# A change to a kernel

A Trainium2 kernel in raw Bass. Each change is traced through the code before it is run; then its result is given, and at the end why.

## The inputs

From the reference program:

~~~python
D_MODEL = 1024
BATCH = 1
SEQ = 1024
DEPTH = 1
DEC_BATCH = 8
DEC_SEQ = 4
PAST_LEN = 8192
PAGE_SIZE = 128
MLA_HEADS = 8
Q_RANK = 384
KV_RANK = 256
NOPE_DIM = 64
ROPE_DIM = 32
V_DIM = 64
ROPE_THETA = 10000.0
SOFTMAX_SCALE = (NOPE_DIM + ROPE_DIM) ** -0.5
Q_BLOCK = 128
RWKV_HEADS = 8
RWKV_HEAD = 64
RWKV_DIM = RWKV_HEADS * RWKV_HEAD
W_LORA = 64
A_LORA = 64
G_LORA = 128
SHIFT_DIM = 3 * RWKV_DIM + W_LORA + A_LORA + G_LORA
GN_EPS = 64e-5
IN_DIM = Q_RANK + KV_RANK + ROPE_DIM + SHIFT_DIM + 2 * D_MODEL
IN_SPLITS = (Q_RANK, Q_RANK + KV_RANK, Q_RANK + KV_RANK + ROPE_DIM, Q_RANK + KV_RANK + ROPE_DIM + SHIFT_DIM)
RWKV_SPLITS = (RWKV_DIM, 2 * RWKV_DIM, 3 * RWKV_DIM, 3 * RWKV_DIM + W_LORA, 3 * RWKV_DIM + W_LORA + A_LORA)
FFN_DIM = 2816
PLE_DIM = 256
NORM_EPS = 1e-6
kernel_name = "mla_rwkv7_gated_macaron_decode_step"
~~~

The reference program's inputs, by name, type and shape:

~~~text
x_prompt: float32 [1, 1024, 1024]
x_sample: float32 [8, 4, 1024]
p_prompt: float32 [1, 1, 1024, 256]
p_sample: float32 [1, 8, 4, 256]
cache_ckv: float32 [1, 640, 128, 256]
cache_kpe: float32 [1, 640, 128, 32]
state_wkv: float32 [1, 8, 8, 64, 64]
state_shift: float32 [1, 8, 1792]
page_table: int32 [8, 64]
ffn1_pre_g: float32 [1, 1024]
ffn1_wg: float32 [1, 1024, 2816]
ffn1_wu: float32 [1, 1024, 2816]
ffn1_wd: float32 [1, 2816, 1024]
ffn1_post_g: float32 [1, 1024]
mix_pre_g: float32 [1, 1024]
w_in: float32 [1, 1024, 4512]
q_norm_g: float32 [1, 384]
w_uq: float32 [1, 384, 768]
kv_norm_g: float32 [1, 256]
w_uk: float32 [1, 256, 8, 64]
w_uv: float32 [1, 256, 8, 64]
w_oa: float32 [1, 512, 1024]
rwkv_mu: float32 [1, 1792]
rwkv_w0: float32 [1, 512]
rwkv_w_up: float32 [1, 64, 512]
rwkv_a0: float32 [1, 512]
rwkv_a_up: float32 [1, 64, 512]
rwkv_g_up: float32 [1, 128, 512]
rwkv_k_k: float32 [1, 512]
rwkv_k_a: float32 [1, 512]
rwkv_r_k: float32 [1, 8, 64]
rwkv_ln_w: float32 [1, 512]
rwkv_ln_b: float32 [1, 512]
w_ob: float32 [1, 512, 1024]
w_out: float32 [1, 1024, 1024]
mix_post_g: float32 [1, 1024]
ffn2_pre_g: float32 [1, 1024]
ffn2_wg: float32 [1, 1024, 2816]
ffn2_wu: float32 [1, 1024, 2816]
ffn2_wd: float32 [1, 2816, 1024]
ffn2_post_g: float32 [1, 1024]
ple_pre_g: float32 [1, 1024]
w_ple_gate: float32 [1, 1024, 1024]
w_ple_proj: float32 [1, 256, 1024]
ple_post_g: float32 [1, 1024]
~~~

## The kernel

This version passes the check below. Parts that the changes do not touch are left out, as marked.

~~~python
from contextlib import ExitStack
import numpy as np
import concourse.bass as bass
from concourse import mybir
F32 = mybir.dt.float32
F32R = mybir.dt.float32r
I32 = mybir.dt.int32
ALU = mybir.AluOpType
ACT = mybir.ActivationFunctionType
AX = mybir.AxisListType
P = 128
D_MODEL, SEQ, DEC_BATCH, DEC_SEQ = 1024, 1024, 8, 4
# ... lines 13 to 19 left out
MLA_HEADS, Q_RANK, KV_RANK, NOPE, ROPE, V_DIM = 8, 384, 256, 64, 32, 64
# ... lines 21 to 88 left out
class Norm:
# ... lines 90 to 99 left out
    def act_squares(self, act, x):
        if self.summed:
            return
        for c in range(self.chunks):
            if c == 0:
                act.activation(self.total[:, 0:T], x[:, 0, :], ACT.Square).then_inc(self.sq_ready, 1)
                continue
# ... lines 107 to 130 left out
    def dve_diag(self, dve):
# ... lines 132 to 134 left out
        for a, b in self.SPANS:
            t0, t1 = a // P, -(-b // P)
            shape = [P, t1 - t0, P]
            dve.tensor_tensor(self.diag[:, t0:t1, :],
                              self.env.ident[:, :].rearrange("p (a n) -> p a n", a=1).broadcast_to(shape),
                              self.rs[:, t0:t1].rearrange("p (n a) -> p n a", a=1).broadcast_to(shape),
# ... lines 141 to 161 left out
def gain_split(nc, act, dve, x, g, hi, lo, hi_ready, lo_ready, first_weights, x_in=None):
    for c in range(x.shape[1]):
# ... lines 164 to 169 left out
        if dve is not None:
            dve.wait_ge(hi_ready, c + 1)
            dve.scalar_tensor_tensor(out=lo[:, c, :], in0=x[:, c, :], scalar=g[:, c:c + 1],
                                     in1=hi[:, c, :], op0=ALU.mult, op1=ALU.subtract).then_inc(lo_ready, 1)
def ffn_phase(nc, env, name, x, g_col, wgu, wd, buf, x_src=None, reading=None):
    NS = NF // 2
    LOOP_FROM, LOOP_TO = 3, NS - 1
    with Phase(nc) as ctx:
# ... lines 178 to 186 left out
        after = NextNorm(nc, ctx, name, buf)
# ... lines 188 to 238 left out
        def _(sp):
# ... lines 240 to 247 left out
            def step(s, sv):
                for u in units(s)[1 if sv == 0 else 0:]:
                    load(s, sv, u)
            steps(sp, step)
# ... lines 252 to 260 left out
        def _(act):
# ... lines 262 to 273 left out
            def step(s, sv):
# ... lines 275 to 295 left out
            for s in range(LOOP_FROM):
                step(s, s)
            with act.Fori(0, (LOOP_TO - LOOP_FROM + 1) // 2 - 1) as i:
                for k in range(2):
                    step(i * 2 + (LOOP_FROM + k), LOOP_FROM + k)
            for s in range(LOOP_TO - 1, NS + 1):
                step(s, s)
        @block.vector
        def _(dve):
# ... lines 305 to 340 left out
            def step(s, sv):
# ... lines 342 to 377 left out
            for s in range(LOOP_FROM):
                step(s, s)
            with dve.Fori(0, (LOOP_TO - LOOP_FROM + 1) // 2 - 1) as i:
                for k in range(2):
                    step(i * 2 + (LOOP_FROM + k), LOOP_FROM + k)
            for s in range(LOOP_TO - 1, NS + 1):
                step(s, s)
# ... lines 385 to 388 left out
        def _(pe):
# ... lines 390 to 402 left out
            def step(s, sv):
# ... lines 404 to 423 left out
            steps(pe, step)
class Units:
    def __init__(self, nc, ctx, name, src, cols, per=1):
# ... lines 427 to 432 left out
        self.raw, self.hi, self.lo = sb("raw", F32), sb("hi", F32R), sb("lo", F32R)
# ... lines 434 to 445 left out
    def split_lo(self, dve, i, k):
        dve.wait_ge(self.hi_done, i * 2 + (k + 1))
        dve.tensor_tensor(self.lo[:, k % 2, :], self.raw[:, k % 2, :], self.hi[:, k % 2, :],
# ... lines 449 to 451 left out
    def product(self, pe, out, k, first, chunks, x_hi, x_lo, tokens, x_ready=None):
        for c in range(chunks):
            if x_ready is not None:
                pe.wait_ge(x_ready, c + 1)
            w = slice((first + c) * P, (first + c + 1) * P)
            mm = mm3(pe, out, self.hi[:, k % 2, w], self.lo[:, k % 2, w],
# ... lines 458 to 546 left out
def residual_phase(nc, env, name, x, g_col, coef, res, h_out, buf, stored, summed, last=False):
    with Phase(nc) as ctx:
# ... lines 549 to 577 left out
        def add_old(eng, c, done):
            eng.wait_ge(scaled, c + 1)
            eng.tensor_tensor(x[:, c, :], x[:, c, :], old[:, c, :], ALU.add).then_inc(done, 1)
# ... lines 581 to 600 left out
def pairs(eng, first, last, body):
    for k in range(2):
        body(first, k)
    with eng.Fori(first + 1, last) as i:
# ... lines 605 to 610 left out
def merge_phase(nc, env, x, oa_dram, yb_dram, proj, w_units):
    HC, NI = KC // 2, KC // 2
    with Phase(nc) as ctx:
# ... lines 614 to 632 left out
        def _(sp):
# ... lines 634 to 636 left out
            def step(i, k):
# ... lines 638 to 646 left out
            pairs(sp, 0, NI, step)
# ... lines 648 to 735 left out
        after = NextNorm(nc, ctx, "pl", buf)
# ... lines 737 to 998 left out
def prompt_attention_phase(nc, env, q_t, k_t, v, mask, oa_dram):
    H, NB = MLA_HEADS, SEQ // P
    with Phase(nc) as ctx:
# ... lines 1002 to 1086 left out
        def _(dve):
# ... lines 1088 to 1099 left out
            def normalise(qb):
# ... lines 1101 to 1105 left out
                dve.tensor_tensor(o_tok[:, qb % 2, :].rearrange("p (h v) -> p h v", h=H),
                                  ps_o[:, :].rearrange("p (h v) -> p h v", h=H),
                                  rinv[:, qb, :].rearrange("p (h a) -> p h a", a=1).broadcast_to([P, H, V_DIM]),
# ... lines 1109 to 1146 left out
def sample_attention_phase(nc, env, q_lat, q_pe, cache, page_table, row_number, same_query, new_rows, new_cols,
# ... lines 1148 to 1159 left out
    with Phase(nc) as ctx:
# ... lines 1161 to 1229 left out
        def _(sp):
            for m in range(QUAD):
                sp.dma_start(row_no[m * ROWS:(m + 1) * ROWS, :], row_number[0:ROWS, :]).then_inc(consts_in, 16)
            for dst, src in ((table[:, :], page_table.broadcast_to([P, NB * N_PAGES])),
# ... lines 1234 to 1283 left out
        def _(act):
# ... lines 1285 to 1292 left out
            def body(n, j):
                for t in range(NS):
# ... lines 1295 to 1301 left out
                    if not has_group(n - 1):
                        continue
# ... lines 1304 to 1321 left out
        def _(dve):
# ... lines 1323 to 1329 left out
            dve.tensor_tensor(own_s[0:NQ, :, :], ps_m[0:NQ, 0:T_DEC].rearrange("p (b n) -> p b n", b=NB),
                              mask[:, :].rearrange("p (a n) -> p a n", a=1).broadcast_to([NQ, NB, DEC_SEQ]),
# ... lines 1332 to 1343 left out
            def softmax(n, j, t):
# ... lines 1345 to 1358 left out
                if t == 1:
# ... lines 1360 to 1364 left out
                    dve.tensor_copy(top4[:, :, :], top[:, :].rearrange("p (a n) -> p a n", a=1)
                                    .broadcast_to([1, QUAD, NQ])).then_inc(max4, 1)
# ... lines 1367 to 1399 left out
            dve.tensor_tensor(acc[:, :, :], acc[:, :, :], inv[:, :].rearrange("p (n a) -> p n a", a=1)
                              .broadcast_to([P, NB, KV_RANK]), ALU.mult).then_inc(scaled, 1)
# ... lines 1402 to 1405 left out
            for half in range(2):
                r = slice(half * V_DIM, (half + 1) * V_DIM)
                ins = dve.tensor_copy(o_t[r, :, :], ps_s[r, half, 0:4 * T_DEC].rearrange("p (c t) -> p c t", c=4))
# ... lines 1409 to 1564 left out
                .then_inc(last_in, 16)
            sp.wait_ge(last_in, 16)
            sp.dma_start(new_shift, last[:, :, :]).then_inc(stored, 16)
            sp.wait_ge(stored, 16)
        @block.vector
        def _(dve):
            for n in range(2):
                dve.memset(padded[:, n, 0:1], 0.0).then_inc(zeroed, 1)
            dve.wait_ge(zeroed, 2)
            dve.wait_ge(loaded, 16 * 7)
            shift_mix(nc, dve, dve, padded[:, 0, :], diff, lw, mu[:, 0:1], (diffed, mixed), 0)
            shift_mix(nc, dve, dve, padded[:, 1, :], diff, lg, mu[:, 1:2], (diffed, mixed), 1)
        @block.scalar
        def _(act):
            act.wait_ge(mixed, 2)
            act.activation(lw[0:64, :], lw[0:64, :], ACT.Tanh).then_inc(acted, 1)
            act.wait_ge(mixed, 4)
            act.activation(lg[:, :], lg[:, :], ACT.Sigmoid).then_inc(acted, 1)
def rwkv_phase(nc, env, masks, lw, lg, proj, shift, params, lora_w, not_start, state_in, yb_dram,
               wkv_prompt, wkv_sample):
    LEVELS, GT, BANKS, HB = 4, 3, 7, P // 2
    HALVES = [slice(0, HB), slice(HB, P)]
    HEADS = [slice(0, 64), slice(64, P)]
    NI, GC = NPAIR * GT, GT * P
    WIDTH = [GC, GC, 2 * P + T_DEC]
    SAMPLE = 2 * P
    with Phase(nc) as ctx:
        def sb(n, shape):
            return ctx.enter_context(nc.sbuf_tensor(f"rw_{n}", shape, F32))
        def sem(n):
            return ctx.enter_context(nc.semaphore(f"rw_{n}"))
        starts, lora, par = sb("starts", [P, T]), sb("lora", [P, 3, RWKV_DIM]), sb("par", [P, NPAIR, N_PAR])
        padded = sb("padded", [P, GT, 3, 1 + GC])
        k, r, kk, kk2 = (sb(n, [P, GC]) for n in ("k", "r", "kk", "kk2"))
        sg, cum, e_r, to_end = (sb(n, [P, GC]) for n in ("sg", "cum", "e_r", "to_end"))
        a_in, gate, rk = sb("a_in", [P, GC]), sb("gate", [P, GC]), sb("rk", [P, GC])
        ar = sb("ar", [P, GT, GT, 2, P])
        bt, kt, bh, kh, v = (sb(n, [P, GT, GC]) for n in ("bt", "kt", "bh", "kh", "v"))
        g_out, bonus = sb("g_out", [P, 4, GC]), sb("bonus", [P, 4, GC])
        e_c = sb("e_c", [P, GT, 16])
        y, y_sq, y_inv = sb("y", [P, 2, GC]), sb("y_sq", [P, GC]), sb("y_inv", [P, GC])
        tok = sb("tok", [P, GT, 5, P])
        prod = sb("prod", [P, GT, 2, 4, HB])
        xx = sb("xx", [P, GT, 4, HB])
        step = sb("step", [P, GT, 2, HB])
        gh = sb("gh", [P, GT, 2, P])
        rg, y_in = sb("rg", [P, GT, P]), sb("y_in", [P, GT, P])
        b_exp, k_exp = sb("b_exp", [P, 16, P]), sb("k_exp", [P, 16, P])
        decay, trans, add = (sb(n, [P, 16, 64]) for n in ("decay", "trans", "add"))
        s, s_none = sb("s", [P, 2, 64]), sb("s_none", [P, 64])
        s0, s1 = sb("s0", [P, DEC_BATCH, 64]), sb("s1", [P, DEC_BATCH, 64])
        ps = ctx.enter_context(nc.psum_tensor("rw_ps", [P, 8, 512], F32))
        consts_in, zeroed, s0_in = sem("consts_in"), sem("zeroed"), sem("s0_in")
        loaded = [sem(f"loaded{g}") for g in range(GT)]
        done, by_act, by_dve = sem("done"), sem("by_act"), sem("by_dve")
        expanded, seeded, decayed, rg_done = (sem(n) for n in ("expanded", "seeded", "decayed", "rg_done"))
        k_diffed, k_mixed, r_diffed, r_mixed, v_diffed, v_mixed = (sem(n) for n in
            ("k_diffed", "k_mixed", "r_diffed", "r_mixed", "v_diffed", "v_mixed"))
        kk_done, squared, logged, rooted = (sem(n) for n in ("kk_done", "squared", "logged", "rooted"))
        scanned, ended, cum_read, exped = sem("scanned"), sem("ended"), sem("cum_read"), sem("exped")
        gate_done, kp_done, rk_done, kn_done, bb_done, a_ready = (sem(n) for n in
            ("gate_done", "kp_done", "rk_done", "kn_done", "bb_done", "a_ready"))
        kh_done, bh_done = sem("kh_done"), sem("bh_done")
        y_squared, y_rooted, y_scaled, affine, with_bonus, gated = (sem(n) for n in
            ("y_squared", "y_rooted", "y_scaled", "affine", "with_bonus", "gated"))
        y_stored = [sem("y_stored0"), sem("y_stored1")]
        s_stored = sem("s_stored")
        block = ctx.enter_context(nc.Block())
        strict4, level_mask, chunk_mask, seeds, ident_half = masks
        def halves(t):
            return 1 if t % NTILE == NTILE - 1 else 2
        def halves_to(t):
            return 2 * (t + 1) - (t + 1) // NTILE
        def pieces_to(i):
            return i + 1 + (i + 1) // GT
        def tiles_of(i):
            return range(i * GT, (i + 1) * GT)
        def start_of(i):
            g = tiles_of(i)
            first = [("turn", t, 0) for t in g]
# ... lines 1645 to 1651 stand in the diff
            rest = [("rgy", t, a) for t in g for a in range(halves(t))]
            return rest + [("trans", t, 0) for t in g] + [("add", t, 0) for t in g]
        def chain_of(i):
            chain = []
            for t in tiles_of(i):
                n = 1 if t % NTILE == NTILE - 1 else P // CHUNK
                chain += [("chain", t, c) for c in range(n)] + [("y", t, 0)]
            return chain
        AHEAD = ("w", "a", "mix_k", "scan", "g", "sq", "mix_r", "norm", "exp", "mix_v", "root", "kp", "kt", "rksum",
                 "ar_r", "kn", "ar_a")
        AFTER = ("mean", "ysq", "var", "yroot", "yscale", "ygate")
        def ahead_of(i):
            return [(kind, i, 0) for kind in AHEAD] if i < NI else []
        def after_of(i):
            return [(kind, i, 0) for kind in AFTER] if 0 <= i < NI else []
        def spread_of(i):
            return [("spread", t, 0) for t in tiles_of(i)]
        def merged(x, more):
            out = []
            for n, item in enumerate(x):
                out += [item] + more[n * len(more) // len(x):(n + 1) * len(more) // len(x)]
            return out
        jobs = ahead_of(0)
        for i in range(NI):
            beside = merged(ahead_of(i + 1), after_of(i - 2)) if i + 1 < NI else after_of(i - 2)
            now = merged(start_of(i), chain_of(i - 1)) if i else start_of(i)
            jobs += merged(now, spread_of(i) + beside) + rest_of(i)
        jobs += merged(chain_of(NI - 1), after_of(NI - 2)) + after_of(NI - 1)
        NO_PE = ("mix_k", "scan", "sq", "mix_r", "exp", "mix_v", "root", "kp", "kt", "ar_r", "kn", "ar_a", "ysq",
                 "yroot", "yscale", "ygate", "spread", "seed")
        pe_jobs = [job for job in jobs if job[0] not in NO_PE]
        index = {job: n for n, job in enumerate(pe_jobs)}
        turns = [job for job in pe_jobs if job[0] != "y"]
        bank_of = {job: m % BANKS for m, job in enumerate(turns)}
        before = {job: turns[m - BANKS] if m >= BANKS else None for m, job in enumerate(turns)}
        bank_of.update({job: BANKS for job in pe_jobs if job[0] == "y"})
        by = {"turn": by_act, "nv": by_act, "rgy": by_act, "add": by_act, "gh": by_act, "w": by_act, "a": by_act, "g": by_act,
              "var": by_act}
        out_by = {job: by.get(job[0], by_dve) for job in pe_jobs}
        emptied, counts = {}, {by_act.num: 0, by_dve.num: 0}
        for job in pe_jobs:
            counts[out_by[job].num] += 1
            emptied[job] = counts[out_by[job].num]
        def wait_out(eng, job):
            eng.wait_ge(out_by[job], emptied[job])
        def wait_done(eng, job):
            eng.wait_ge(done, index[job] + 1)
        def own(t):
            return t % GT
        def slot(t):
            return t // GT % GT
        def chunks(t):
            return DEC_BATCH if t % NTILE == NTILE - 1 else P // CHUNK
        def place(i):
            g = i % GT
            return i // GT, g, WIDTH[g], slice(g * GC, g * GC + WIDTH[g])
        def pieces(g, n, x):
            if g < GT - 1:
                return [(padded[:, g, n, 1:1 + GC], padded[:, g, n, 0:GC], x[:, 0:GC])]
            tail = padded[:, g, n, SAMPLE + 1:SAMPLE + 1 + DEC_BATCH * (DEC_SEQ + 1)]\
                .rearrange("p (b t) -> p b t", t=DEC_SEQ + 1)
            return [(padded[:, g, n, 1:1 + SAMPLE], padded[:, g, n, 0:SAMPLE], x[:, 0:SAMPLE]),
                    (tail[:, :, 1:], tail[:, :, 0:DEC_SEQ],
                     x[:, SAMPLE:SAMPLE + T_DEC].rearrange("p (b t) -> p b t", t=DEC_SEQ))]
        def by_tile(g, x, dst):
            if g < GT - 1:
                return [(ar[:, g, :, dst, :], x[:, 0:GC].rearrange("p (n t) -> p n t", t=P))]
            return [(ar[:, g, 0:2, dst, :], x[:, 0:SAMPLE].rearrange("p (n t) -> p n t", t=P)),
                    (ar[:, g, 2, dst, 0:T_DEC], x[:, SAMPLE:SAMPLE + T_DEC])]
        LOADS = [16, 16, 16 * 7]
        @block.sync
        def _(sp):
            def load(i):
                p, g, _, _ = place(i)
                if i >= GT:
                    sp.wait_ge(k_mixed, pieces_to(i - GT))
                    sp.wait_ge(r_mixed, pieces_to(i - GT))
                    sp.wait_ge(v_mixed, pieces_to(i - GT))
                units = proj[U_RW + p:U_RW + p + 9:4]
                if g == 0:
# ... lines 1732 to 1777 left out
        def _(pool):
# ... lines 1779 to 1785 left out
            pool.tensor_copy(seeds[:, 0, 0:HB:2], ident_half[:, 1:HB:2]).then_inc(zeroed, 1)
            for kind, i, _ in jobs:
                if kind == "scan":
# ... lines 1789 to 1792 left out
                    for lo, hi, c in [(0, GC, CHUNK)] if g < GT - 1 else [(0, SAMPLE, CHUNK), (SAMPLE, w, DEC_SEQ)]:
                        x = cum[:, lo:hi].rearrange("p (n t) -> p n t", t=c)
                        ins = pool.tensor_tensor(to_end[:, lo:hi].rearrange("p (n t) -> p n t", t=c),
                                                 x[:, :, c - 1:c].broadcast_to([P, (hi - lo) // c, c]), x,
# ... lines 1797 to 1826 left out
                elif kind == "spread":
# ... lines 1828 to 1832 left out
                    for dst, col in ((b_exp, 2), (k_exp, 3)):
                        pool.tensor_tensor(dst[:, 4 * o:4 * o + n, :],
                                           tok[:, o, col:col + 1, :].broadcast_to([P, n, P]),
                                           m.rearrange("p (n a) -> p n a", a=1).broadcast_to([P, n, P]),
# ... lines 1837 to 1841 left out
                    pool.tensor_tensor(decay[:, 4 * o:4 * o + n, :],
                                       ident_half.rearrange("p (a n) -> p a n", a=1).broadcast_to([P, n, 64]),
                                       e_c[:, slot(t), c0:c0 + n].rearrange("p (n a) -> p n a", a=1)
                                       .broadcast_to([P, n, 64]), ALU.mult).then_inc(decayed, 1)
        @block.scalar
        def _(act):
            act.wait_ge(consts_in, 16 * 5)
            for job in jobs:
                kind, i, _ = job
# ... lines 1851 to 1887 left out
                if kind in NO_PE or out_by[job] is not by_act:
                    continue
                bank = ps[:, bank_of[job], :]
                wait_done(act, job)
                if kind in ("w", "a", "g", "var"):
# ... lines 1893 to 1909 left out
                    continue
# ... lines 1911 to 1918 left out
                elif kind == "rgy":
                    half = job[2]
                    if t >= GT:
                        wait_out(act, ("y", t - GT, 0))
                    act.wait_ge(rg_done, halves_to(t - 1) + half + 1)
                    dst, src = y_in[:, o, HALVES[half]], bank[:, HB:P]
# ... lines 1925 to 1935 left out
        def _(dve):
# ... lines 1937 to 1940 left out
                dve.wait_ge(loaded[g], LOADS[g] * (p + 1))
                if n < 2:
                    for cur, prev, out in pieces(g, n, x):
                        dve.tensor_tensor(out, prev, cur, ALU.subtract).then_inc(diffed, 1)
                dve.wait_ge(diffed, pieces_to(i))
                for cur, prev, out in pieces(g, n, x):
                    dve.scalar_tensor_tensor(out=out, in0=out, scalar=par[:, p, PAR_MU + n:PAR_MU + n + 1], in1=cur,
                                             op0=ALU.mult, op1=ALU.add).then_inc(mixed, 1)
            for job in jobs:
                kind, i, a = job
                if kind == "seed":
                    o = own(i)
                    wait_out(dve, ("products", i, 1))
                    dve.tensor_tensor(xx[:, o, :, :], xx[:, o, :, :],
                                      ident_half.rearrange("p (a n) -> p a n", a=1).broadcast_to([P, 4, HB]),
                                      ALU.add).then_inc(seeded, 1)
                    continue
                if kind in NO_PE:
                    p, g, w, cols = place(i)
                    if kind == "mix_k":
                        wait(dve, kh_done, i)
                        wait(dve, a_ready, i)
                        mix(i, 1, k[:, :], k_diffed, k_mixed)
                        dve.wait_ge(k_mixed, pieces_to(i))
                        dve.tensor_scalar(kk[:, 0:w], k[:, 0:w], par[:, p, PAR_KK:PAR_KK + 1], None, ALU.mult)\
                            .then_inc(kk_done, 1)
                    elif kind == "scan":
                        wait_out(dve, ("w", i, 0))
                        dve.tensor_tensor_scan(cum[:, 0:w], starts[:, cols], sg[:, 0:w], 0.0, ALU.mult, ALU.add)\
                            .then_inc(scanned, 1)
                    elif kind == "mix_r":
                        mix(i, 0, r[:, :], r_diffed, r_mixed)
                    elif kind == "mix_v":
                        mix(i, 2, v[:, g, :], v_diffed, v_mixed)
                    elif kind == "kp":
                        wait_out(dve, ("a", i, 0))
                        dve.tensor_scalar(gate[:, 0:w], a_in[:, 0:w], -1.0, par[:, p, PAR_KA:PAR_KA + 1],
                                          ALU.add, ALU.mult).then_inc(gate_done, 1)
                        dve.wait_ge(gate_done, i + 1)
                        dve.scalar_tensor_tensor(out=k[:, 0:w], in0=gate[:, 0:w], scalar=1.0, in1=k[:, 0:w],
                                                 op0=ALU.add, op1=ALU.mult).then_inc(kp_done, 1)
                    elif kind == "kt":
                        dve.wait_ge(kp_done, i + 1)
                        dve.wait_ge(exped, i + 1)
                        dve.wait_ge(r_mixed, pieces_to(i))
                        dve.tensor_tensor(kt[:, g, 0:w], k[:, 0:w], cum[:, 0:w], ALU.mult)
                        dve.scalar_tensor_tensor(out=rk[:, 0:w], in0=r[:, 0:w], scalar=par[:, p, PAR_RK:PAR_RK + 1],
                                                 in1=k[:, 0:w], op0=ALU.mult, op1=ALU.mult).then_inc(rk_done, 1)
                    elif kind == "ar_r":
                        for (out, x), (_, e) in zip(by_tile(g, r, 1), by_tile(g, e_r, 1)):
                            dve.tensor_tensor(out, x, e, ALU.mult)
                    elif kind == "kn":
                        dve.wait_ge(rooted, i + 1)
                        dve.tensor_tensor(kk[:, 0:w], kk[:, 0:w], kk2[:, 0:w], ALU.mult).then_inc(kn_done, 1)
                        dve.wait_ge(kn_done, i + 1)
                        dve.tensor_tensor(a_in[:, 0:w], kk[:, 0:w], a_in[:, 0:w], ALU.mult).then_inc(bb_done, 1)
                    elif kind == "ar_a":
                        for (out, x), (_, e) in zip(by_tile(g, kk, 0), by_tile(g, sg, 0)):
                            dve.scalar_tensor_tensor(out=out, in0=x, scalar=-1.0, in1=e, op0=ALU.mult, op1=ALU.mult)
                        dve.wait_ge(bb_done, i + 1)
                        dve.tensor_tensor(bt[:, g, 0:w], a_in[:, 0:w], cum[:, 0:w], ALU.mult).then_inc(a_ready, 1)
                    elif kind == "yscale":
                        dve.wait_ge(y_rooted, i + 1)
                        dve.tensor_tensor(y[:, i % 2, 0:w], y[:, i % 2, 0:w], y_inv[:, 0:w], ALU.mult)\
                            .then_inc(y_scaled, 1)
                    continue
                bank = ps[:, bank_of[job], :]
                if kind in ("norm", "rksum", "mean"):
                    _, g, w, _ = place(i)
                    wait_done(dve, job)
                    if kind == "norm":
                        dve.tensor_scalar(kk2[:, 0:w], bank[:, 0:w], 1e-24, None, ALU.max).then_inc(by_dve, 1)
                    elif kind == "rksum":
                        dve.wait_ge(v_mixed, pieces_to(i))
                        wait(dve, gated, i - 3)
                        dve.tensor_tensor(bonus[:, i % 4, 0:w], bank[:, 0:w], v[:, g, 0:w], ALU.mult)\
                            .then_inc(by_dve, 1)
                    else:
                        dve.scalar_tensor_tensor(out=y[:, i % 2, 0:w], in0=bank[:, 0:w], scalar=-1.0 / 64,
                                                 in1=y[:, i % 2, 0:w], op0=ALU.mult, op1=ALU.add).then_inc(by_dve, 1)
# ... lines 2021 to 2029 stand in the diff
                    dve.tensor_tensor(prod[:, o, a, :, :], bank[:, HB:5 * HB].rearrange("p (m n) -> p m n", m=4),
# ... lines 2031 to 2045 stand in the diff
                    dve.tensor_tensor(rg[:, o, HALVES[a]], bank[:, 0:HB], ar[:, slot(t), o, 1, HALVES[a]], ALU.add)\
                        .then_inc(rg_done, 1)
                elif kind == "trans":
                    n = chunks(t)
                    m = slice(4 * o, 4 * o + n)
                    if t >= GT:
                        wait_done(dve, ("y", t - GT, 0))
                    dve.wait_ge(decayed, t + 1)
                    dve.tensor_tensor(trans[:, m, :], bank[:, 0:n * 64].rearrange("p (a n) -> p a n", a=n),
                                      decay[:, m, :], ALU.add).then_inc(by_dve, 1)
                elif kind == "chain":
                    if a == 0:
                        wait_out(dve, ("add", t, 0))
                    if lt < NTILE - 1:
                        c = lt * (P // CHUNK) + a
                        if c == 1 and t >= NTILE:
                            dve.wait_ge(s_stored, 32 * (t // NTILE))
                        dve.tensor_tensor(s[:, (c + 1) % 2, :], bank[:, 0:64], add[:, 4 * o + a, :], ALU.add)\
                            .then_inc(by_dve, 1)
                    else:
                        dve.tensor_tensor(s1[:, :, :], bank.rearrange("p (a n) -> p a n", n=64),
                                          add[:, 4 * o:4 * o + DEC_BATCH, :], ALU.add).then_inc(by_dve, 1)
                else:
                    w = P if lt < NTILE - 1 else T_DEC
                    wait(dve, y_stored[i % 2], 16 * (i // 2))
                    wait_out(dve, ("rgy", t, halves(t) - 1))
                    dve.tensor_tensor(y[:, i % 2, o * P:o * P + w], bank[:, 0:w], y_in[:, o, 0:w], ALU.add)\
                        .then_inc(by_dve, 1)
        @block.tensor
        def _(pe):
            pe.wait_ge(consts_in, 16 * 5)
            def y_part(t, a):
                bank = ps[:, BANKS, :]
                o, lt = own(t), t % NTILE
                if lt < NTILE - 1:
                    c = lt * (P // CHUNK) + a
                    q = slice(a * CHUNK, (a + 1) * CHUNK)
                    old = s[:, c % 2, :] if c > 0 else s_none[:, :]
                else:
                    q, old = slice(a * DEC_SEQ, (a + 1) * DEC_SEQ), s0[:, a, :]
                for rows in HEADS:
                    mm = pe.matmul(bank[rows, q], old[rows, :], rg[rows, o, q], start=True, stop=True)
                return mm
            for job in pe_jobs:
                kind, i, a = job
                bank = ps[:, bank_of[job], :]
                if kind != "y" and before[job] is not None:
                    wait_out(pe, before[job])
                if kind in ("w", "a", "g", "norm", "rksum", "mean", "var"):
                    p, _, w, cols = place(i)
                    of = slice(p * P, (p + 1) * P)
                    if kind == "w":
                        mm = pe.matmul(bank[:, 0:w], lora[0:64, 0, of], lw[0:64, cols], start=True, stop=True)
                    elif kind == "a":
                        mm = pe.matmul(bank[:, 0:w], lora[64:P, 1, of], lw[64:P, cols], start=True, stop=True)
                    elif kind == "g":
                        mm = pe.matmul(bank[:, 0:w], lora[:, 2, of], lg[:, cols], start=True, stop=True)
                    else:
                        if kind == "norm":
                            pe.wait_ge(squared, i + 1)
                            x = kk2[:, 0:w]
                        elif kind == "rksum":
                            pe.wait_ge(rk_done, i + 1)
                            x = rk[:, 0:w]
                        elif kind == "mean":
                            wait_out(pe, ("y", i * GT + GT - 1, 0))
                            x = y[:, i % 2, 0:w]
                        else:
                            pe.wait_ge(y_squared, i + 1)
                            x = y_sq[:, 0:w]
# ... lines 2116 to 2121 stand in the diff
                    if o == 0:
                        pe.wait_ge(a_ready, t // GT + 1)
                        pe.wait_ge(kh_done, t // GT + 1)
                        pe.wait_ge(bh_done, t // GT + 1)
                        pe.wait_ge(v_mixed, pieces_to(t // GT))
                        pe.wait_ge(zeroed, 10)
                    for m, x in enumerate((ar[:, g, o, 0, :], v[:, g, cols], bh[:, g, cols], kh[:, g, cols])):
                        mm = pe.transpose(bank[:, m * P:(m + 1) * P], x, env.ident[:, :])
                elif kind == "products":
                    rows = HEADS[a]
                    for half in HALVES:
                        tokens = slice(o * P + half.start, o * P + half.stop)
                        pe.matmul(bank[half, 0:HB], ar[rows, g, o, 0, half], bt[rows, g, tokens],
                                  start=True, stop=True)
                    for m, x in enumerate((bt, kt)):
                        for half in HALVES:
# ... lines 2138 to 2162 stand in the diff
                        for half in HALVES:
                            mm = pe.matmul(bank[half, of], prod[half, o, h, 2, :], tok[half, o, 1, of],
# ... lines 2165 to 2171 stand in the diff
                                           tok[half, o, 0:5:4, of], start=True, stop=True)
                elif kind == "rgy":
                    half = HALVES[a]
                    wait_out(pe, ("gh", t, 0))
                    for h, of in enumerate(HEADS):
                        pe.matmul(bank[of, 0:HB], gh[half, o, 0, of], prod[half, o, h, 1, :], start=True, stop=True)
                    for h, of in enumerate(HEADS):
                        pe.matmul(bank[of, HB:P], gh[half, o, 1, of], prod[half, o, h, 1, :],
                                  start=True, stop=False)
                    for h, of in enumerate(HEADS):
                        mm = pe.matmul(bank[of, HB:P], tok[half, o, 1, of], prod[half, o, h, 3, :],
                                       start=False, stop=True)
                elif kind == "trans":
                    n = chunks(t)
                    pe.wait_ge(expanded, 2 * (t + 1))
                    for of in HEADS:
                        mm = pe.matmul(bank[of, 0:n * 64], gh[:, o, 0, of], b_exp[:, 4 * o:4 * o + n, of],
                                       start=True, stop=True)
                elif kind == "add":
                    for c in range(chunks(t)):
                        q, m = slice(c * 64, (c + 1) * 64), 4 * o + c
                        for of in HEADS:
                            pe.matmul(bank[of, q], b_exp[:, m, of], gh[:, o, 1, of], start=True, stop=False)
                        for of in HEADS:
                            mm = pe.matmul(bank[of, q], k_exp[:, m, of], tok[:, o, 1, of], start=False, stop=True)
                elif kind == "chain":
                    if a == 0:
                        pe.wait_ge(rg_done, halves_to(t))
                        wait_out(pe, ("trans", t, 0))
                        if t > 0:
                            wait_out(pe, ("y", t - 1, 0))
                    if lt < NTILE - 1:
                        c = lt * (P // CHUNK) + a
                        if c > 0:
                            wait_out(pe, ("chain", t, a - 1) if a else ("chain", t - 1, P // CHUNK - 1))
                        old = s[:, c % 2, :] if c > 0 else s_none[:, :]
                        for of in HEADS:
                            mm = pe.matmul(bank[of, 0:64], trans[of, 4 * o + a, :], old[of, :], start=True, stop=True)
                        mm.then_inc(done, 1)
                        if a < P // CHUNK - 1:
                            y_part(t, a)
                        continue
                    pe.wait_ge(s0_in, 16 * (t // NTILE + 1))
                    for c in range(DEC_BATCH):
                        for of in HEADS:
                            mm = pe.matmul(bank[of, c * 64:(c + 1) * 64], trans[of, 4 * o + c, :], s0[of, c, :],
                                           start=True, stop=True)
                    mm.then_inc(done, 1)
                    continue
                else:
                    for c in ([P // CHUNK - 1] if lt < NTILE - 1 else range(DEC_BATCH)):
                        mm = y_part(t, c)
                mm.then_inc(done, 1)
def load_constants(nc, copies):
    with Phase(nc) as ctx:
        constants_in = ctx.enter_context(nc.semaphore("constants_in"))
        block = ctx.enter_context(nc.Block())
        @block.sync
        def _(sp):
            for dst, src in copies:
                sp.dma_start(dst, src).then_inc(constants_in, 16)
            sp.wait_ge(constants_in, 16 * len(copies))
class Env:
    pass
GAINS = ("ffn1_pre_g", "ffn1_post_g", "mix_pre_g", "mix_post_g",
         "ffn2_pre_g", "ffn2_post_g", "ple_pre_g", "ple_post_g")
def build(nc, a, o):
    def scratch(name, shape):
        return nc.dram_tensor(name, shape, F32, kind="Internal").ap()
    proj = scratch("proj", [N_IN, P, T])
    h1, h2, h3 = (scratch(n, [P, KC, T]) for n in ("h1", "h2", "h3"))
    oa_dram, yb_dram = scratch("oa", [P, 4, T]), scratch("yb", [P, NPAIR, T])
    new_rows, new_cols = scratch("new_rows", [T_DEC, LAT]), scratch("new_cols", [LAT, T_DEC])
    with ExitStack() as kept:
        def sb(n, shape, ctx=kept):
            return ctx.enter_context(nc.sbuf_tensor("c_" + n, shape, F32))
        env = Env()
        env.ident, env.ones, env.block_ones = sb("ident", [P, P]), sb("ones", [P, P]), sb("block_ones", [P, P])
        env.eps, env.gn_eps = sb("eps", [P, 1]), sb("gn_eps", [P, 1])
        env.pool_pages = [kept.enter_context(nc.semaphore(f"pool_pages{r}")) for r in range(4)]
# ... lines 2252 to 2308 left out
def _constants():
# ... lines 2310 to 2339 left out
    out = dict(ident=ident, same_query=(i[:, None] % T_DEC == i[None, :] % T_DEC), row_number=i[:, None], ones=np.ones((P, P)), block_ones=same_head, eps=np.full((P, 1), NORM_EPS),
               gn_eps=np.full((P, 1), GN_EPS), cos_sin=cos_sin, rot=rot, causal=causal, new_mask=new_mask,
               strict=strict, level=level, seed=seed, in_chunk=in_chunk,
               not_start=np.broadcast_to(start[None, :], (P, T)))
    return {k: v.astype(np.float32) for k, v in out.items()}
def _lay_out(w):
# ... lines 2346 to 2356 left out
    first = Q_RANK + KV_RANK
    kpe = np.zeros((D_MODEL, P), np.float32)
    kpe[:, NOPE:QK] = w_in[:, first:first + ROPE]
    a["w_in_units"] = np.concatenate([_columns(w_in[:, first + ROPE:]), _columns(w_in[:, :first]), _columns(kpe)])
# ... lines 2361 to 2405 left out
~~~

## The check

Each version is built for the chip and then run in the instruction-level simulator with its race detector on. The run must end, and the outputs must be finite and agree with the reference within bounds. A version can fail by a data race, a semaphore race, a deadlock, NaN or inf, wrong values, a read of memory that it has not written, or a refusal by the build. The simulator fills memory that was never written with NaN and refuses most reads of bytes that still belong to an earlier tile.

## Change 1, to the kernel above

~~~diff
--- before.py
+++ after.py
@@ -1645,7 +1645,7 @@
             first += [("products", t, h) for t in g for h in range(2)]
             first += [("seed", t, 0) for t in g]
             for lv in range(LEVELS):
-                first += [("off", t, lv) for t in g] + [("grow", t, lv) for t in g]
+                first += [("off", i, lv), ("grow_t", i, lv)] + ([("grow", i, lv)] if lv < LEVELS - 1 else [])
             return first + [("nv", t, 0) for t in g] + [("gh", t, 0) for t in g]
         def rest_of(i):
             g = tiles_of(i)
@@ -2021,9 +2021,21 @@
                     continue
                 if out_by[job] is by_act and kind != "rgy":
                     continue
+                wait_done(dve, job)
+                if kind in ("off", "grow", "grow_t"):
+                    three = bank[:, 0:GT * P].rearrange("p (t n) -> p t n", t=GT)
+                    if kind == "off":
+                        dve.tensor_tensor(step[:, :, :, :].rearrange("p t h n -> p (t h) n"),
+                                          bank[:, 0:GT * P].rearrange("p (m n) -> p m n", n=HB),
+                                          level_mask(a).rearrange("p (h n) -> p h n", h=1)
+                                          .broadcast_to([P, 2 * GT, HB]), ALU.mult).then_inc(by_dve, 1)
+                    else:
+                        lo = 2 if kind == "grow_t" else 0
+                        x = xx[:, :, lo:lo + 2, :].rearrange("p t m n -> p t (m n)")
+                        dve.tensor_tensor(x, x, three, ALU.add).then_inc(by_dve, 1)
+                    continue
                 t, o, lt = i, own(i), i % NTILE
                 i = t // GT
-                wait_done(dve, job)
                 if kind == "products":
                     if t >= GT:
                         wait_done(dve, ("rgy", t - GT, halves(t - GT) - 1))
@@ -2031,15 +2043,6 @@
                                       strict4(t), ALU.mult)
                     dve.tensor_tensor(xx[:, o, a:a + 3:2, :], bank[:, 0:2 * HB].rearrange("p (m n) -> p m n", m=2),
                                       seeds, ALU.mult).then_inc(by_dve, 1)
-                elif kind == "off":
-                    dve.tensor_tensor(step[:, o, :, :], bank[:, 0:2 * HB].rearrange("p (h n) -> p h n", h=2),
-                                      level_mask(a).rearrange("p (h n) -> p h n", h=1).broadcast_to([P, 2, HB]),
-                                      ALU.mult).then_inc(by_dve, 1)
-                elif kind == "grow":
-                    lo = 2 if a == LEVELS - 1 else 0
-                    dve.tensor_tensor(xx[:, o, lo:4, :], xx[:, o, lo:4, :],
-                                      bank[:, lo * HB:4 * HB].rearrange("p (m n) -> p m n", n=HB), ALU.add)\
-                        .then_inc(by_dve, 1)
                 elif kind == "rgy":
                     if t >= GT:
                         wait_done(dve, ("y", t - GT, 0))
@@ -2116,6 +2119,26 @@
                         mm = pe.matmul(bank[:, 0:w], env.block_ones[:, :], x, start=True, stop=True)
                     mm.then_inc(done, 1)
                     continue
+                if kind in ("off", "grow", "grow_t"):
+                    if kind == "off" and a == 0:
+                        pe.wait_ge(seeded, GT * (i + 1))
+                    elif kind == "off":
+                        wait_out(pe, ("grow_t", i, a - 1))
+                        wait_out(pe, ("grow", i, a - 1))
+                    else:
+                        wait_out(pe, ("off", i, a))
+                    for n in range(2 * GT):
+                        o, h = n // 2, n % 2
+                        for half in HALVES:
+                            q = bank[half, n * HB:(n + 1) * HB]
+                            if kind == "off":
+                                mm = pe.matmul(q, prod[half, o, h, 0, :], xx[half, o, h, :], start=True, stop=True)
+                            elif kind == "grow":
+                                mm = pe.matmul(q, xx[half, o, 2 + h, :], step[half, o, h, :], start=True, stop=True)
+                            else:
+                                mm = pe.matmul(q, step[half, o, h, :], xx[half, o, 2 + h, :], start=True, stop=True)
+                    mm.then_inc(done, 1)
+                    continue
                 t, o, lt, g = i, own(i), i % NTILE, slot(i)
                 cols = slice(o * P, (o + 1) * P)
                 if kind == "turn":
@@ -2138,25 +2161,6 @@
                             tokens = slice(o * P + half.start, o * P + half.stop)
                             mm = pe.matmul(bank[half, HB + m * P:HB + (m + 1) * P], x[rows, g, tokens],
                                            ar[rows, g, o, :, half], start=True, stop=True)
-                elif kind == "off":
-                    if a == 0:
-                        pe.wait_ge(seeded, t + 1)
-                    else:
-                        wait_out(pe, ("grow", t, a - 1))
-                    for h in range(2):
-                        for half in HALVES:
-                            mm = pe.matmul(bank[half, h * HB:(h + 1) * HB], prod[half, o, h, 0, :],
-                                           xx[half, o, h, :], start=True, stop=True)
-                elif kind == "grow":
-                    wait_out(pe, ("off", t, a))
-                    for h in range(2):
-                        if a < LEVELS - 1:
-                            for half in HALVES:
-                                pe.matmul(bank[half, h * HB:(h + 1) * HB], xx[half, o, 2 + h, :],
-                                          step[half, o, h, :], start=True, stop=True)
-                        for half in HALVES:
-                            mm = pe.matmul(bank[half, (2 + h) * HB:(3 + h) * HB], step[half, o, h, :],
-                                           xx[half, o, 2 + h, :], start=True, stop=True)
                 elif kind == "nv":
                     wait_out(pe, ("turn", t, 0))
                     for h, of in enumerate(HEADS):
@@ -2165,7 +2169,7 @@
                                            start=True, stop=True)
                 elif kind == "gh":
                     wait_out(pe, ("nv", t, 0))
-                    wait_out(pe, ("grow", t, LEVELS - 1))
+                    wait_out(pe, ("grow_t", t // GT, LEVELS - 1))
                     for h, of in enumerate(HEADS):
                         for half in HALVES:
                             mm = pe.matmul(bank[half, h * P:(h + 1) * P], xx[half, o, 2 + h, :],
~~~

### Trace

1. The hunks, in order.
   - `start_of`: per-tile ("off", t, lv) and ("grow", t, lv) become per-piece ("off", i, lv), ("grow_t", i, lv) and, for lv < 3, ("grow", i, lv).
   - DVE, first hunk: `wait_done` moves up. A new branch handles the three kinds over three tiles at once: bank columns 0:384, `step`, `xx` and one `by_dve` increment each.
   - DVE, second hunk: the per-tile off and grow branches go.
   - PE, first hunk: a new branch with 12 matmuls per job, waits on `seeded` and `by_dve`, and one `done` increment.
   - PE, second hunk: the per-tile off and grow branches go.
   - `gh` now waits for ("grow_t", t // GT, LEVELS - 1).

2. Shapes and space. PE writes `bank[half, n * HB:(n + 1) * HB]` for n = 0..5, so the last run is columns 320:384 of a 512-column fp32 bank (1536 of 2048 bytes). DVE off reads `bank[:, 0:GT * P]` as [P, 6, 64], the mask is broadcast to [P, 6, 64], and `step` is flattened from [P, 3, 2, 64] to [P, 6, 64]. Column order n = 2·o + h matches (t h). In the grow branch, `xx[:, :, lo:lo + 2, :]` becomes [P, 3, 128] against `three` [P, 3, 128]. These match. Each DVE instruction has one PSUM input, and the PE output is fp32. No allocation grows.

3. Accumulation bits. Every new matmul has `start=True, stop=True`. By the Trainium skill's PSUM page, a first matmul clears only bits, not data, in its bank and quadrants. Nothing accumulates later in these jobs, so earlier columns of the bank keep their values. This closes.

4. Counters. Kinds off, grow and grow_t are absent from `by`, so `out_by` gives `by_dve`. Each is one DVE instruction with one increment, which agrees with `emptied`. PE does one `done` increment per job, which agrees with `index`. The moved `wait_done(dve, job)` still precedes every later branch that reads a bank. Bank reuse through `before` covers the new kinds because they are in `turns`.

5. First trip by hand. For i = 0, `start_of(0)` has 3 + 6 + 3 + 11 + 3 + 3 = 29 items. The inserted list has 3 spreads and 17 ahead kinds, 20 in all. `merged` puts `more[n*20//29:(n+1)*20//29]` after item n. Off0 is item 12, grow_t0 item 13, grow0 item 14. After item 12 nothing is inserted; after item 13 comes `more[8]`, which is "sq" and in `NO_PE`.
   The PE sequence has 5 ahead jobs (w, a, g, norm, rksum) at indices 0–4, turns at 5–7, products(0,0), (0,1), (1,0) at 8–10, w at 11, products(1,1) 12, products(2,0) 13, a 14, products(2,1) 15, g 16, off0 17, grow_t0 18, grow0 19. So grow_t0 and grow0 are adjacent on the PE.
   The `by_dve` counts are norm 1, rksum 2, six products up to 8, off0 9, grow_t0 10, grow0 11.

6. Question: when may each of those two touch `xx`? PE grow_t0 reads `step[half, o, h, :]` and `xx[half, o, 2 + h, :]`. Its last matmul raises `done` to 19. DVE at grow_t0 does `wait_done`, that is done >= 19, and then writes `xx[:, :, 2:4, :]` with `lo = 2 if kind == "grow_t" else 0`.
   PE grow0 then runs `pe.matmul(q, xx[half, o, 2 + h, :], step[half, o, h, :], ...)`: its stationary operand is the same `xx[:, :, 2:4, :]`. The only waits ahead of it are `wait_out(pe, before[job])` and `wait_out(pe, ("off", i, a))`. The latter is by_dve >= 9, already met for grow_t0.
   Nothing makes PE wait for by_dve >= 10, and nothing makes DVE wait for done >= 20 before writing.

7. Could the bank wait supply the order? Seven turns before grow0, counting back, come grow_t0, off0, g, products(2,1), a, products(2,0), products(1,1). So `before` is products(1,1), with by_dve 6, below 10. It supplies no order. "sq" between the two adds no PE instruction and no PE wait. DVE's own work between off0 and grow_t0 in `jobs` is nothing more, so DVE arrives at the wait while PE works. The two accesses on the same bytes are unordered: DVE writes while twelve PE matmuls load those rows. The engines run independently unless a semaphore is between them, by the Trainium skill's architecture page.

8. Did the removed code have this hazard? The old grow put both products in one job with one `done`, and DVE added `xx[:, o, lo:4, :]` only after it. All PE reads of `xx` 2:4 preceded the write. Splitting the job in two released DVE after the first half.

9. Would the numbers change? If grow reads the updated transpose, it computes X·step + X·step·step. With block-off-diagonal steps the second term could vanish, but the masks' contents are left out, and a torn read mixes old and new rows either way. The values do not settle it; the unordered pair does.

10. Remaining places. Off at level a > 0 waits for both grow_t and grow of a − 1, so its read of `xx` 0:2 is ordered. DVE off at level a writes `step` after `done` of off, which on PE follows the grow matmuls of a − 1; the skill says matmuls complete in program order, so that read is over. Level 3 has only grow_t, and `gh` waits for it. Off0 waits `seeded` >= GT·(i + 1) = 3, covering three seeds. The next piece's products wait for the rgy job of t − GT, which follows gh's reads of `xx`. These close.

11. Levels 1 and 2, and later pieces, repeat the pair. Where chain jobs fall between, an inserted PE wait may order it by chance, but piece 0 level 0 has none.

12. Forecast. One fault is found, present on every schedule: the DVE grow_t write of `xx[:, :, 2:4, :]` against the PE grow read of the same bytes, with no semaphore between. The race detector should meet it at the first piece, before any output is compared.

Verdict before the run: it fails with a data race (chance of passing: 4 in 100).

### Result

The version failed with a data race.

~~~text
RaceCondition: Single-core race (core 0)
WRITE(rw_xx) without proper synchronization with prior op READ(rw_xx) which is PE instruction #11436, but this WRITE is only synchronized with PE instructions through #11435.
Prior Instruction I-15622 :  PE Matmult wait:S[rw_by_dve]>=9 out=[dt.float32@rw_ps_set+2560:[[4096, 64], [1, 64]]] in=[dt.float32@rw_step_set:[[384, 64], [1, 64]], dt.float32@rw_xx_set+128:[[768, 64], [1, 64]]] start_tensor_calc=True stop_tensor_calc=True tile_size=(64, 64) tile_position=(0, 0) 
Current Instruction I-13642 : DVE TensorTensor wait:S[rw_done]>=19 out=[dt.float32@rw_xx_set+128:[[768, 128], [256, 3], [1, 128]]] in=[dt.float32@rw_xx_set+128:[[768, 128], [256, 3], [1, 128]], dt.float32@rw_ps_set+2048:[[4096, 128], [1, 384]]] op=AluOpType.add  update:S[rw_by_dve]++1
~~~

## Trying a fix

Step 6 found it: DVE I-13642 is grow_t0 (`S[rw_done]>=19`, bank column 2048), ordered only through PE #11435; PE I-15622, #11436, is grow0 (`S[rw_by_dve]>=9`, column 2560), reading `xx` at +128. Both PE reads must precede that write; issuing grow first ensures this at every level.

~~~diff
--- before.py
+++ after.py
@@ -1646,5 +1646,5 @@
             first += [("seed", t, 0) for t in g]
             for lv in range(LEVELS):
-                first += [("off", i, lv), ("grow_t", i, lv)] + ([("grow", i, lv)] if lv < LEVELS - 1 else [])
+                first += [("off", i, lv)] + ([("grow", i, lv)] if lv < LEVELS - 1 else []) + [("grow_t", i, lv)]
             return first + [("nv", t, 0) for t in g] + [("gh", t, 0) for t in g]
         def rest_of(i):
~~~

With grow first, DVE's early write touches only `xx` 0:2, which PE grow_t does not read. DVE's write of 2:4 waits for grow_t's `done`, which follows every grow matmul. The next off still waits for both outputs, and `index`, `emptied` and `before` are rebuilt from the new order. No wait is added, so no new cycle is expected. The remaining risk is a fault later in the run that this race hid. Chance of passing: 92 in 100.

The patched version passed the check.

The run confirms the cause: with grow issued first the check passes, though the patched version was not run on a chip. The patch cures the fault by order alone. It adds no wait and keeps the three-tile jobs. The same line serves levels 0 to 2, and level 3 has only grow_t, so no other place needs mending. The pass showed no later fault hidden by the race.

## Why change 1 failed

Inside this phase's block PE and DVE are ordered only by semaphores: a write must be ordered, by such a wait or by a chain of them, after every earlier read of its bytes on the other engine. The rule comes from the message and from the code's waits. Before the change one `done` covered both products.

In the patched order, that grow's reads are over when grow_t's `done` is raised rests on the Trainium skill's TensorE page: matmuls start and complete in program order.

On a chip the hazard is real by the architecture page. Whether values change is not run: the added term is X·step·step, and the contents of `level_mask`, which may make it zero, are not printed.

The trace in hindsight. The forecast was right, by the true cause. Step 6 decided it, and step 7 rightly dismissed the bank wait. Step 5's indices and counts hold when recounted.

Step 9 rested on masks whose contents are left out and left the values open; the result does not settle them. Step 11's remark on chain jobs ordering the pair by chance was a guess, not run. The result settles that the pair is unordered at the first piece's level 0. The patched version bears out step 10 as far as the check goes: no further fault showed.

To carry over. When one job that reads a buffer in two products and updates it afterwards is split into two jobs, check that the update released by the first job's completion does not overwrite an operand which the second still reads.
